# A change to a kernel

A Trainium2 kernel in Tile. Each change is traced through the code before it is run; then its result is given, and at the end why.

## The inputs

From the reference program:

~~~python
D_MODEL = 1024
BATCH = 1
SEQ = 256
DEPTH = 2
CHUNK = 64
Q_BLOCK = 128
EPS = 1e-6
A_HEADS = 8
A_NOPE = 64
A_ROPE = 32
A_VDIM = 64
A_QLORA = 256
A_KVLORA = 128
ROPE_THETA = 10000.0
B_HEADS = 4
B_DIM = 64
POOL_WINDOWS = (2, 4, 8, 16)
POOL_CH = 64
A_WIDTH = A_HEADS * A_VDIM
B_WIDTH = B_HEADS * B_DIM
C_WIDTH = len(POOL_WINDOWS) * POOL_CH
D_MIX = A_WIDTH + B_WIDTH + C_WIDTH
A_IN = A_QLORA + A_KVLORA + A_ROPE
B_IN = 3 * B_WIDTH
D_IN = A_IN + B_IN + C_WIDTH
N_GROUPS = 4
EXPERTS_PER_GROUP = 8
TOP_K_INNER = 2
D_EXPERT = 256
kernel_name = 'hybrid_mla_stickbreak_pool_hmoe'
_drawn_inputs = setup_inputs
def setup_inputs(seed: int = 0) -> dict:
    key = jax.random.key(seed)
    ks = jax.random.split(key, 20)
    L, D = DEPTH, D_MODEL
    def nrm(k, shape, fan_in):
        return jax.random.normal(k, shape, jnp.float32) * (fan_in ** -0.5)
    def gain(k, shape):
        return 1.0 + 0.02 * jax.random.normal(k, shape, jnp.float32)
    return {
        'x': jax.random.normal(ks[0], (BATCH, SEQ, D), jnp.float32),
        'norm1_g': gain(ks[1], (L, D)),
        'w_in': nrm(ks[2], (L, D, D_IN), D),
        'q_norm_g': gain(ks[3], (L, A_QLORA)),
        'w_uq': nrm(ks[4], (L, A_QLORA, A_HEADS * (A_NOPE + A_ROPE)), A_QLORA),
        'kv_norm_g': gain(ks[5], (L, A_KVLORA)),
        'w_ukv': nrm(ks[6], (L, A_KVLORA, A_HEADS * (A_NOPE + A_VDIM)), A_KVLORA),
        'pool_w': nrm(ks[7], (L, len(POOL_WINDOWS), POOL_CH, POOL_CH), POOL_CH),
        'pool_scale': gain(ks[8], (L, C_WIDTH)),
        'w_out': nrm(ks[9], (L, D_MIX, D), D_MIX),
        'norm2_g': gain(ks[10], (L, D)),
        'w_group': nrm(ks[11], (L, D, N_GROUPS), D),
        'b_group': 0.01 * jax.random.normal(ks[12], (L, N_GROUPS), jnp.float32),
        'w_expert': nrm(ks[13], (L, D, N_GROUPS * EXPERTS_PER_GROUP), D),
        'b_expert': 0.01 * jax.random.normal(ks[14], (L, N_GROUPS * EXPERTS_PER_GROUP), jnp.float32),
        'w_gate': nrm(ks[15], (L, N_GROUPS, EXPERTS_PER_GROUP, D, D_EXPERT), D),
        'w_up': nrm(ks[16], (L, N_GROUPS, EXPERTS_PER_GROUP, D, D_EXPERT), D),
        'w_down': nrm(ks[17], (L, N_GROUPS, EXPERTS_PER_GROUP, D_EXPERT, D), D_EXPERT),
        'final_g': gain(ks[18], (D,)),
    }
def setup_inputs(seed=0):
    import zlib
    import numpy as np
    out = dict(_drawn_inputs(seed))
    spreads = {}
    factors = {'q_norm_g': 8.0, 'kv_norm_g': 2.823, 'b_group': 3.026, 'final_g': 8.481, 'b_expert': 3.218}
    for name, (base, spread) in spreads.items():
        noise = np.random.default_rng([zlib.crc32(name.encode()), seed]).standard_normal(out[name].shape)
        drawn = base * np.exp(spread * noise) if base else spread * noise
        out[name] = __import__('jax').numpy.asarray(drawn.astype(out[name].dtype))
    for name, factor in factors.items():
        out[name] = (out[name] * factor).astype(out[name].dtype)
    return out
~~~

## The kernel

This version passes the check below.

~~~python
from collections import deque
from contextlib import ExitStack
import numpy as np
import concourse.bass as bass
import concourse.tile as tile
from concourse import mybir
F32 = mybir.dt.float32
I32 = mybir.dt.int32
U32 = mybir.dt.uint32
AF = mybir.ActivationFunctionType
OP = mybir.AluOpType
AX = mybir.AxisListType
L, S, D = 2, 256, 1024
NH, NE, CAP = 8, 32, 32
WIN = (2, 4, 8, 16)
EPS = 1e-6
BIG = 1e30
NSLOT = 22
NV = 57
TAIL = 4
SM_UK, SM_UV, SM_PW, SM_RT = 0, 512, 1024, 1280
class Ring:
    def __init__(self, nc, pool, n):
        self.nc = nc
        self.slots = [pool.tile([128, 2048], F32, name=f"ring{i}") for i in range(n)]
        self.idle = deque(range(n))
        self.reserve = 0
        self.stream = deque()
        self.live = {}
    def pump(self):
        while self.stream and len(self.idle) > self.reserve:
            name, src = self.stream.popleft()
            i = self.idle.popleft()
            self.nc.sync.dma_start(self.slots[i][:src.shape[0], :src.shape[1]], src)
            self.live[name] = i
            while self.stream and callable(self.stream[0]):
                self.stream.popleft()()
    def take(self, name):
        i = self.idle.popleft()
        self.reserve = max(0, self.reserve - 1)
        self.live[name] = i
        return self.slots[i]
    def get(self, name):
        return self.slots[self.live[name]]
    def drop(self, *names, hold=0):
        self.idle.extend(self.live.pop(n) for n in names)
        self.reserve += hold
        self.pump()
def v3(t, a, b, c0=0):
    return t[:, c0:c0 + a * b].rearrange("p (a b) -> p a b", a=a)
class Net:
    def __init__(self, tc, ctx, a):
        self.tc, self.nc, self.a = tc, tc.nc, a
        nc = self.nc
        big = ctx.enter_context(tc.tile_pool(name="big", bufs=1))
        cst = ctx.enter_context(tc.tile_pool(name="cst", bufs=1))
        self.sm = ctx.enter_context(tc.tile_pool(name="sm", bufs=2))
        psp = ctx.enter_context(tc.tile_pool(name="ps", bufs=1, space=bass.MemoryType.PSUM))
        ctx.enter_context(tc.manual_schedule())
        self.ps = psp.tile([128, 8, 512], F32, name="ps")
        self.x = big.tile([128, 2, D], F32, name="x")
        self.ss, self.xq = None, {}
        self.ring = r = Ring(nc, big, NSLOT)
        def load_x(q):
            return lambda: nc.sync.dma_start(self.x[:, :, q * 256:q * 256 + 256], a["x"][q])
        def w(l, k, *idx):
            for i in idx:
                r.stream.append((f"{k}{i}.{l}", a[k][l, i]))
        def we(l, g, *idx):
            for i in idx:
                r.stream.append((f"we{g * 12 + i}.{l}", a["we"][(l * 8 + g) * 12 + i]))
        load_x(0)()
        for k, q in (("wa", 1), ("wqk", 2)):
            w(0, k, 0)
            r.stream.append(load_x(q))
        r.stream.append(load_x(3))
        w(0, "wa", 1)
        w(0, "wqk", 1)
        for l in range(L):
            w(l, "wvu", 0, 1)
            r.stream.append((f"uq.{l}", a["uq"][l]))
            r.stream.append((f"sm.{l}", a["small"][l]))
            w(l, "wo", 3, 2, 0, 1)
            for g in range(8 - TAIL):
                we(l, g, *range(12))
            for g in range(8 - TAIL, 8):
                we(l, g, *range(8))
            for q in range(4):
                for g in range(8 - TAIL, 8):
                    we(l, g, 8 + q)
                if l + 1 < L:
                    w(l + 1, ("wa", "wqk", "wa", "wqk")[q], q // 2)
        r.stream.append(("fg", a["fg"]))
        r.reserve = 7
        c = lambda n, *s, dt=F32: cst.tile([128, *s], dt, name=n)
        self.vec = c("vec", L, NV)
        nc.scalar.dma_start(self.vec, a["vec"])
        self.tq = c("tq", 2, 256)
        self.tk = c("tk", 2, 64)
        self.band = c("band", 4, 160)
        self.mask = c("mask", 384)
        self.ident, self.ones, self.nones = c("ident", 128), c("ones", 128), c("nones", 128)
        self.ntri, self.lower = c("ntri", 128), c("lower", 128)
        self.iota, self.half = c("iota", 32), c("half", 4)
        g = nc.gpsimd
        g.memset(self.ones, 1.0)
        g.memset(self.nones, -1.0)
        g.memset(self.half, -0.5)
        g.affine_select(self.ident, self.ones, pattern=[[1, 128]], compare_op=OP.is_equal, fill=0.0,
                        base=0, channel_multiplier=-1)
        r.pump()
        g.affine_select(self.ntri, self.nones, pattern=[[-1, 128]], compare_op=OP.is_ge, fill=0.0,
                        base=0, channel_multiplier=1)
        g.affine_select(self.lower, self.ones, pattern=[[1, 128]], compare_op=OP.is_gt, fill=0.0,
                        base=0, channel_multiplier=-1)
        nc.scalar.dma_start(self.tk, a["tk"])
        nc.scalar.dma_start(self.tq[64:128, 0], a["tq"])
        nc.scalar.dma_start(self.tq[0:64, 1], a["tq"])
        g.memset(self.tq[0:64, 0], 96.0 ** -0.5)
        g.memset(self.tq[64:128, 1], 96.0 ** -0.5)
        g.memset(self.mask, 0.0)
        g.memset(self.mask[0:64, 64:128], -BIG)
        g.memset(self.mask[0:64, 320:384], -BIG)
        g.iota(self.iota, pattern=[[1, 32]], base=0, channel_multiplier=0,
               allow_small_or_imprecise_dtypes=True)
        nc.scalar.dma_start(self.band, a["band"])
    def mm(self, out, lhsT, rhs, start, stop):
        self.nc.tensor.matmul(out, lhsT, rhs, start=start, stop=stop, skip_group_check=True)
    def tr(self, out, in_):
        self.nc.tensor.transpose(out, in_, self.ident)
    def ev(self, eng, out, in_, scale=None):
        nc = self.nc
        if eng == "a":
            nc.scalar.activation(out, in_, AF.Copy, scale=1.0 if scale is None else scale)
        elif scale is None:
            nc.vector.tensor_copy(out, in_)
        else:
            nc.vector.tensor_scalar(out, in_, scale, None, op0=OP.mult)
    def squares(self, q, junk, engines="aa"):
        if q == 0:
            self.ss = self.sm.tile([128, 2, 4], F32, name="ss")
        for t in range(2):
            xs, acc = self.x[:, t, q * 256:q * 256 + 256], self.ss[:, t, q:q + 1]
            if engines[t] == "a":
                self.nc.scalar.activation(junk[:, t * 256:t * 256 + 256], xs, AF.Square, accum_out=acc)
            else:
                self.nc.vector.scalar_tensor_tensor(junk[:, t * 256:t * 256 + 256], xs, 1.0, xs, op0=OP.mult,
                                                    op1=OP.mult, accum_out=acc)
    def inv_rms(self, name):
        nc = self.nc
        s = self.sm.tile([128, 2], F32, name="s")
        r = self.sm.tile([128, 2], F32, name=name)
        nc.vector.tensor_reduce(s, self.ss, axis=AX.X, op=OP.add)
        nc.vector.tensor_scalar(s, s, 1.0 / D, EPS, op0=OP.mult, op1=OP.add)
        nc.gpsimd.tensor_tensor(r, s, self.half[:, 0:2], op=OP.pow)
        return r
    def transpose_x(self, xT, q, gain, bank):
        b = self.ps[:, bank]
        for i in range(2):
            for t in range(2):
                k = 2 * q + i
                self.tr(b[:, i * 256 + t * 128:i * 256 + t * 128 + 128], self.x[:, t, k * 128:k * 128 + 128])
        for i in range(2):
            self.ev("av"[i], xT[:, 2 * q + i], b[:, i * 256:i * 256 + 256], gain[:, 2 * q + i:2 * q + i + 1])
    def arrive(self, l, q):
        if q == 0:
            self.xT, self.cw = v3(self.ring.take("xT"), 8, 256), self.ring.take("cw")
        self.transpose_x(self.xT, q, self.vec[:, l, 0:8], 3)
        self.squares(q, self.cw)
    def project_in(self, l, q, part):
        ps, xv, mm = self.ps, self.xT, self.mm
        for i in range(2):
            k = 2 * q + i
            if part < 2:
                w = v3(self.ring.get(f"wa{k // 4}.{l}"), 4, 416)[:, k % 4]
                mm(ps[:, 4 + part, 0:416], xv[:, k, part * 128:part * 128 + 128], w, k == 0, k == 7)
            else:
                w = v3(self.ring.get(f"wqk{k // 4}.{l}"), 4, 512)[:, k % 4]
                for b in (2 * part - 4, 2 * part - 3):
                    mm(ps[:, b // 2, b % 2 * 256:b % 2 * 256 + 256], w[:, b * 128:b * 128 + 128], xv[:, k],
                       k == 0 and b % 2 == 0, k == 7)
        if q % 2 and part == 1:
            self.ring.drop(f"wa{q // 2}.{l}")
        if q % 2 and part == 3:
            self.ring.drop(f"wqk{q // 2}.{l}")
    def mixers(self, l):
        nc, ps, ring, vec = self.nc, self.ps, self.ring, self.vec
        sm, mm, ev, tr = self.sm, self.mm, self.ev, self.tr
        V, A, G = nc.vector, nc.scalar, nc.gpsimd
        nc.scalar.preload_act_table_set("natural_log_exp_and_others")
        xv, cw = self.xT, self.cw
        r1 = self.inv_rms("r1")
        dg = v3(cw, 2, 128, 1024)
        for t in range(2):
            V.tensor_scalar(dg[:, t], self.ident, r1[:, t:t + 1], None, op0=OP.mult)
        for t in range(2):
            mm(ps[:, 3, t * 128:t * 128 + 128], self.ones, dg[:, t], True, True)
        bw = ring.take("bw")
        rb, qk, dT = v3(bw, 2, 256), v3(bw, 4, 256, 512), v3(bw, 2, 256, 1536)
        A.activation(rb[:, 0], ps[:, 3, 0:256], AF.Copy, scale=0.125)
        A.activation(rb[:, 1], ps[:, 3, 0:256], AF.Copy)
        sq, s2 = sm.tile([128, 2, 2], F32, name="sq"), sm.tile([128, 2, 2], F32, name="s2")
        for t in range(2):
            A.activation(cw[:, 0:256], ps[:, 4 + t, 0:256], AF.Square, scale=r1[:, t:t + 1],
                         accum_out=sq[:, t, 0:1])
            A.activation(cw[:, 256:384], ps[:, 4 + t, 256:384], AF.Square, scale=r1[:, t:t + 1],
                         accum_out=sq[:, t, 1:2])
        V.tensor_scalar(sq[:, :, 0], sq[:, :, 0], 1.0 / 256, EPS, op0=OP.mult, op1=OP.add)
        V.tensor_scalar(sq[:, :, 1], sq[:, :, 1], 1.0 / 128, EPS, op0=OP.mult, op1=OP.add)
        G.tensor_tensor(s2, sq, self.half.rearrange("p (a b) -> p a b", a=2), op=OP.pow)
        V.tensor_tensor(s2, s2, r1[:, :, None].to_broadcast([128, 2, 2]), op=OP.mult)
        cn, krot = v3(cw, 2, 384), v3(cw, 2, 128, 768)
        cqT, ckT = v3(cw, 2, 256, 1024), cw[:, 1536:1792]
        kt = v3(cw, 4, 32, 1792)
        for t in range(2):
            p = ps[:, 4 + t]
            V.tensor_scalar(cn[:, t, 0:256], p[:, 0:256], s2[:, t, 0:1], None, op0=OP.mult)
            A.activation(cn[:, t, 256:384], p[:, 256:384], AF.Copy, scale=s2[:, t, 1:2])
            r = r1[:, t:t + 1]
            V.scalar_tensor_tensor(kt[:, 2 * t], p[:, 384:416], r, self.tk[:, t, 0:32], op0=OP.mult, op1=OP.mult)
            V.scalar_tensor_tensor(kt[:, 2 * t + 1, 0:16], p[:, 400:416], r, self.tk[:, t, 32:48],
                                   op0=OP.mult, op1=OP.mult)
            V.scalar_tensor_tensor(kt[:, 2 * t + 1, 16:32], p[:, 384:400], r, self.tk[:, t, 48:64],
                                   op0=OP.mult, op1=OP.mult)
            V.tensor_tensor(krot[:, t].rearrange("p (a b) -> p a b", a=4),
                            kt[:, 2 * t, None, :].to_broadcast([128, 4, 32]),
                            kt[:, 2 * t + 1, None, :].to_broadcast([128, 4, 32]), op=OP.add)
        for b in range(2):
            V.tensor_tensor(qk[:, 2 * b:2 * b + 2], v3(ps[:, b], 2, 256),
                            rb[:, b:b + 1].to_broadcast([128, 2, 256]), op=OP.mult)
        vt = ring.take("vt")
        va, vu = v3(vt, 2, 512), v3(vt, 2, 512, 1024)
        w = [v3(ring.get(f"wvu{i}.{l}"), 4, 512) for i in range(2)]
        def values_in(t):
            for k in range(8):
                mm(ps[:, 6 + t], xv[:, k, t * 128:t * 128 + 128], w[k // 4][:, k % 4], k == 0, k == 7)
        values_in(0)
        for t in range(2):
            for j in range(2):
                tr(ps[:, 4, j * 256 + t * 128:j * 256 + t * 128 + 128], cn[:, t, j * 128:j * 128 + 128])
            tr(ps[:, 5, t * 128:t * 128 + 128], cn[:, t, 256:384])
            tr(ps[:, 5, 256 + t * 128:256 + t * 128 + 128], krot[:, t])
        kT = ring.take("kT")
        kv = v3(kT, 8, 256)
        for j in range(2):
            ev("v", cqT[:, j], ps[:, 4, j * 256:j * 256 + 256], vec[:, l, 16 + j:17 + j])
        ev("v", ckT, ps[:, 5, 0:256], vec[:, l, 18:19])
        ev("a", kv[64:128, 0::2], ps[64:128, 5, None, 256:512].to_broadcast([64, 4, 256]))
        ev("a", kv[0:64, 1::2], ps[0:64, 5, None, 256:512].to_broadcast([64, 4, 256]))
        zb = ps[:, 0:4]
        for h in range(4):
            r, j = slice(64 * (h % 2), 64 * (h % 2) + 64), h // 2
            mm(zb[:, h, 0:256], qk[r, 2 + j, 0:128], qk[r, j], True, True)
            mm(zb[:, h, 256:384], qk[r, 2 + j, 128:256], qk[r, j, 128:256], False, True)
        az, sp = ring.take("az"), ring.take("sp")
        az, sp = v3(az, 4, 384), v3(sp, 4, 384)
        for h in (0, 2):
            hs = slice(h, h + 2)
            A.activation(az[:, hs], zb[:, hs, 0:384], AF.Abs)
            A.activation(az[:, hs], az[:, hs], AF.Exp, scale=-1.0)
            A.activation(az[:, hs], az[:, hs], AF.Ln, bias=1.0)
        for h in range(0, 4):
            V.scalar_tensor_tensor(sp[:, h], zb[:, h, 0:384], 0.0, az[:, h], op0=OP.max, op1=OP.add)
            d = sp[:, h].rearrange("p (b q) -> p b q", b=3)[:, 0::2]
            G.affine_select(d, d, pattern=[[0, 2], [1, 128]], compare_op=OP.is_gt, fill=0.0, base=0,
                            channel_multiplier=-1)
        ev("a", vu[:, 0], ps[:, 6], r1[:, 0:1])
        values_in(1)
        ev("a", vu[:, 1], ps[:, 7], r1[:, 1:2])
        ring.drop(f"wvu0.{l}", f"wvu1.{l}", "xT", hold=3)
        qT = ring.take("qT")
        qv = v3(qT, 8, 256)
        uq = ring.get(f"uq.{l}").rearrange("p (r h c) -> p r h c", r=2, h=8)
        small = ring.get(f"sm.{l}")
        for j in range(4):
            b = ps[:, 4 + j % 2]
            for e in range(2):
                for rc in range(2):
                    mm(b[:, e * 256:e * 256 + 256], uq[:, rc, 2 * j + e], cqT[:, rc], rc == 0, rc == 1)
            V.tensor_tensor(qv[:, 2 * j:2 * j + 2], v3(b, 2, 256), self.tq, op=OP.mult)
        ring.drop(f"uq.{l}")
        for j in range(2):
            b = ps[:, 6 + j]
            for e in range(2):
                c = SM_UK + (2 * j + e) * 128
                mm(b[:, e * 256:e * 256 + 256], small[:, c:c + 128], ckT, True, True)
            ev("a", kv[0:64, 4 * j:4 * j + 4:2], v3(b, 2, 256)[0:64])
            ev("v", kv[64:128, 4 * j + 1:4 * j + 4:2], v3(b, 2, 256)[64:128])
        for t in range(2):
            mm(ps[:, 4 + t], ckT[:, t * 128:t * 128 + 128], small[:, SM_UV:SM_UV + 512], True, True)
            ev("av"[t], va[:, t], ps[:, 4 + t])
        ring.drop("cw")
        for h in range(4):
            mm(zb[:, h, 0:384], self.ntri, sp[:, h], False, False)
            mm(zb[:, h, 128:256], self.nones, sp[:, h, 256:384], False, True)
        for h in (0, 2):
            A.activation(sp[:, h:h + 2], zb[:, h:h + 2, 0:384], AF.Exp)
        for h in range(4):
            d = sp[:, h].rearrange("p (b q) -> p b q", b=3)[:, 0::2]
            G.affine_select(d, d, pattern=[[0, 2], [1, 128]], compare_op=OP.is_gt, fill=0.0, base=0,
                            channel_multiplier=-1)
        mx = ring.take("mx")
        mv = v3(mx, 8, 256)
        for wi in range(4):
            o = ps[64 * (wi % 2):64 * (wi % 2) + 64, 6, wi // 2 * 256:wi // 2 * 256 + 256]
            u0, u1 = (vu[:, t, 256 + wi * 64:320 + wi * 64] for t in range(2))
            bd = self.band[:, wi]
            mm(o[:, 0:128], u0, bd[:, 0:128], True, True)
            mm(o[:, 144:256], u1, bd[:, 16:128], True, True)
            mm(o[:, 128:144], u1, bd[:, 144:160], True, False)
            mm(o[:, 128:144], u0, bd[:, 128:144], False, True)
        ev("v", dT, v3(ps[:, 6], 2, 256))
        for j in range(2):
            mm(ps[:, 7, j * 256:j * 256 + 256], small[:, SM_PW + j * 128:SM_PW + j * 128 + 128], dT[:, j], True, True)
        for j in range(2):
            ev("a", mv[:, 6 + j], ps[:, 7, j * 256:j * 256 + 256], vec[:, l, 19 + j:20 + j])
        pw = v3(ring.take("pw"), 5, 384)
        mxm, sums = sm.tile([128, 8, 2], F32, name="mxm"), sm.tile([128, 8, 2], F32, name="sums")
        def scores(h):
            b, s = ps[:, 4 + h % 2], pw[:, h % 3]
            mm(b[:, 0:128], qv[:, h, 0:128], kv[:, h, 0:128], True, True)
            mm(b[:, 128:384], qv[:, h, 128:256], kv[:, h], True, True)
            V.tensor_tensor(s, b[:, 0:384], self.mask, op=OP.add)
            V.tensor_reduce(mxm[:, h, 0:1], s[:, 0:128], axis=AX.X, op=OP.max, negate=True)
            V.tensor_reduce(mxm[:, h, 1:2], s[:, 128:384], axis=AX.X, op=OP.max, negate=True)
            A.activation(s[:, 0:128], s[:, 0:128], AF.Exp, bias=mxm[:, h, 0:1], accum_out=sums[:, h, 0:1])
            A.activation(s[:, 128:384], s[:, 128:384], AF.Exp, bias=mxm[:, h, 1:2], accum_out=sums[:, h, 1:2])
            V.reciprocal(sums[:, h], sums[:, h])
            V.tensor_scalar(s[:, 0:128], s[:, 0:128], sums[:, h, 0:1], None, op0=OP.mult)
            V.tensor_scalar(s[:, 128:384], s[:, 128:384], sums[:, h, 1:2], None, op0=OP.mult)
        def turn(h):
            s = pw[:, h % 3]
            for j in range(3):
                tr(ps[:, 6, j * 128:j * 128 + 128], s[:, j * 128:j * 128 + 128])
            ev("a", pw[:, 3 + h % 2], ps[:, 6, 0:384])
        def values(o, h, v, p):
            r = slice(64 * (h % 2), 64 * (h % 2) + 64)
            c = slice(h * 64, h * 64 + 64)
            mm(o[r, 0:256], v[:, 0, c], p[:, 0:256], True, False)
            mm(o[r, 128:256], v[:, 1, c], p[:, 256:384], False, True)
        scores(0)
        scores(1)
        for h in range(4):
            values(ps[:, 7, h // 2 * 256:h // 2 * 256 + 256], h, vu, sp[:, h])
        ev("a", mv[:, 4:6], v3(ps[:, 7], 2, 256))
        ring.drop("az", "sp", "bw", hold=2)
        po = ps[:, 0:4]
        def project(c, first=False, last=False):
            w = v3(ring.get(f"wo{c // 2}.{l}"), 2, 1024)[:, c % 2]
            for t in range(2):
                for n in range(2):
                    mm(po[:, 2 * t + n], mv[:, c, t * 128:t * 128 + 128], w[:, n * 512:n * 512 + 512], first, last)
            if c % 2:
                ring.drop(f"wo{c // 2}.{l}")
        project(6, True)
        turn(0)
        scores(2)
        turn(1)
        scores(3)
        project(7)
        for j in range(4):
            for h in (2 * j, 2 * j + 1):
                values(ps[:, 7, 0:256], h, va, pw[:, 3 + h % 2])
            ev("a", mv[:, j], ps[:, 7, 0:256])
            if j < 3:
                for h in (2 * j + 2, 2 * j + 3):
                    turn(h)
                    if h + 2 < 8:
                        scores(h + 2)
                project((4, 5, 0)[j])
        project(1)
        project(2)
        w = v3(ring.get(f"wo1.{l}"), 2, 1024)[:, 1]
        for n in range(2):
            for t in range(2):
                mm(po[:, 2 * t + n], mv[:, 3, t * 128:t * 128 + 128], w[:, n * 512:n * 512 + 512], False, True)
                xs = self.x[:, t, n * 512:n * 512 + 512]
                V.tensor_tensor(xs, xs, po[:, 2 * t + n], op=OP.add)
        ring.drop("mx", "pw", "qT", "kT", "vt", f"wo1.{l}")
    def route(self, l):
        nc, ps, ring, vec, sm = self.nc, self.ps, self.ring, self.vec, self.sm
        V, A, G = nc.vector, nc.scalar, nc.gpsimd
        T = lambda n, *s: sm.tile([128, *s], F32, name=n, bufs=1)
        tt, bc = V.tensor_tensor, lambda ap, n: ap[:, :, None].to_broadcast([128, 2, n])
        hn, xT = ring.take("hn"), ring.take("x2")
        hv, xv = v3(hn, 2, D), v3(xT, 8, 256)
        wr = v3(ring.get(f"sm.{l}"), 8, 36, SM_RT)
        for q in range(4):
            self.transpose_x(xT=xv, q=q, gain=vec[:, l, 8:16], bank=4 + q % 2)
            self.squares(q, hn, "av")
            if q:
                for k in (2 * q - 2, 2 * q - 1):
                    self.mm(ps[0:36, 6, 0:256], wr[:, k], xv[:, k], k == 0, False)
        for k in (6, 7):
            self.mm(ps[0:36, 6, 0:256], wr[:, k], xv[:, k], False, k == 7)
        r2 = self.inv_rms("r2")
        lT = sm.tile([36, 256], F32, name="lT", bufs=1)
        self.ev("a", lT, ps[0:36, 6, 0:256])
        lg = T("lg", 2, 40)
        G.memset(lg[:, :, 4:8], -BIG)
        for t in range(2):
            self.nc.tensor.transpose(ps[:, 7, t * 64:t * 64 + 36], lT[:, t * 128:t * 128 + 128],
                                     self.ident[0:36, 0:36])
        for t in range(2):
            V.scalar_tensor_tensor(lg[:, t, 8:40], ps[:, 7, t * 64 + 4:t * 64 + 36], r2[:, t:t + 1],
                                   vec[:, l, 25:57], op0=OP.mult, op1=OP.add)
            V.scalar_tensor_tensor(lg[:, t, 0:4], ps[:, 7, t * 64:t * 64 + 4], r2[:, t:t + 1],
                                   vec[:, l, 21:25], op0=OP.mult, op1=OP.add)
        g8, gi, e8, ei = T("g8", 2, 8), sm.tile([128, 2, 8], U32, name="gi"), T("e8", 2, 8), sm.tile(
            [128, 2, 8], U32, name="ei")
        ne, em, h, sel, comb, pos = T("ne", 2, 4), T("em", 2, 32), T("h", 2, 2, 32), T("sel", 2, 32), T(
            "comb", 2, 32), T("pos", 2, 32)
        for t in range(2):
            V.max(g8[:, t], lg[:, t, 0:8])
        for t in range(2):
            V.max_index(gi[:, t], g8[:, t], lg[:, t, 0:8])
        tt(ne, self.iota[:, None, 0:4].to_broadcast([128, 2, 4]), bc(gi[:, :, 0], 4), op=OP.not_equal)
        for t in range(2):
            V.scalar_tensor_tensor(em[:, t].rearrange("p (g e) -> p g e", g=4),
                                   ne[:, t, :, None].to_broadcast([128, 4, 8]), -BIG,
                                   lg[:, t, 8:40].rearrange("p (g e) -> p g e", g=4), op0=OP.mult, op1=OP.add)
        for t in range(2):
            V.max(e8[:, t], em[:, t])
        for t in range(2):
            V.max_index(ei[:, t], e8[:, t], em[:, t])
        for j in range(2):
            tt(h[:, j], self.iota[:, None, :].to_broadcast([128, 2, 32]), bc(ei[:, :, j], 32), op=OP.is_equal)
        tt(sel, h[:, 0], h[:, 1], op=OP.add)
        for t in range(2):
            self.mm(ps[:, 4, t * 32:t * 32 + 32], self.lower, sel[:, t], True, t == 0)
        self.mm(ps[:, 4, 32:64], self.ones, sel[:, 0], False, True)
        for t in range(2):
            self.mm(ps[:, 5, 0:32], self.ones, sel[:, t], t == 0, t == 1)
        ns = T("ns", 2, 32)
        V.tensor_scalar(ns, sel, -1e4, 1e4, op0=OP.mult, op1=OP.add)
        tt(pos, ns, v3(ps[:, 4], 2, 32), op=OP.add)
        st = {}
        self.place(0, st, pos)
        self.ev("a", hv[:, 0], self.x[:, 0], r2[:, 0:1])
        self.ev("a", hv[:, 1], self.x[:, 1], r2[:, 1:2])
        ring.drop("x2", f"sm.{l}", hold=2)
        dl, ex, w = T("dl", 2, 5), T("ex", 2, 5), T("w", 2, 4)
        tt(dl[:, :, 0:4], lg[:, :, 0:4], bc(g8[:, :, 0], 4), op=OP.subtract)
        tt(dl[:, :, 4], e8[:, :, 1], e8[:, :, 0], op=OP.subtract)
        A.activation(ex, dl, AF.Exp)
        nc.scalar.preload_act_table_set("silu_and_others")
        V.tensor_reduce(w[:, :, 0], ex[:, :, 0:4], axis=AX.X, op=OP.add)
        V.tensor_scalar(w[:, :, 1], ex[:, :, 4], 1.0, None, op0=OP.add)
        V.reciprocal(w[:, :, 0:2], w[:, :, 0:2])
        tt(w[:, :, 2], w[:, :, 0], w[:, :, 1], op=OP.mult)
        tt(w[:, :, 3], w[:, :, 2], ex[:, :, 4], op=OP.mult)
        for j in range(2):
            tt(h[:, j], h[:, j], bc(w[:, :, 2 + j], 32), op=OP.mult)
        tt(comb, h[:, 0], h[:, 1], op=OP.add)
        cm = sm.tile([128, 1], F32, name="cm")
        flag = sm.tile([128, 1], I32, name="flag")
        V.tensor_reduce(cm, ps[:, 5, 0:32], axis=AX.X, op=OP.max)
        V.tensor_copy(flag, cm)
        return hv, comb, pos, flag, st
    def place(self, g, st, pos):
        d = self.sm.tile([128, 2, 128], F32, name="d")
        for t in range(2):
            self.nc.vector.tensor_tensor(d[:, t].rearrange("p (e s) -> p e s", e=4),
                                         self.iota[:, None, :].to_broadcast([128, 4, 32]),
                                         pos[:, t, 4 * g:4 * g + 4, None].to_broadcast([128, 4, 32]),
                                         op=OP.is_equal)
        st[g] = [d]
    def experts(self, l, routed):
        nc, ps, ring, vec, sm, mm = self.nc, self.ps, self.ring, self.vec, self.sm, self.mm
        V, A, G = nc.vector, nc.scalar, nc.gpsimd
        hv, comb, pos, flag, st = routed
        tail = {}
        def gather(g):
            wk = ring.take(f"g{g}")
            xs = v3(wk, 8, 128)
            d = st[g][0]
            for n in range(2):
                for k in range(4 * n, 4 * n + 4):
                    for t in range(2):
                        mm(ps[:, n, k % 4 * 128:k % 4 * 128 + 128], hv[:, t, k * 128:k * 128 + 128], d[:, t],
                           t == 0, t == 1)
                V.tensor_tensor(xs[:, 4 * n:4 * n + 4], v3(ps[:, n], 4, 128),
                                vec[:, l, 8 + 4 * n:12 + 4 * n, None].to_broadcast([128, 4, 128]), op=OP.mult)
            for t in range(2):
                d4 = d[:, t].rearrange("p (e s) -> p e s", e=4)
                G.tensor_tensor(d4, d4, comb[:, t, 4 * g:4 * g + 4, None].to_broadcast([128, 4, 32]), op=OP.mult)
            st[g] += [xs, wk[:, 1024:2048]]
        def hidden(g):
            xs = st[g][1]
            for hf in range(2):
                w = [v3(ring.get(f"we{g * 12 + hf * 4 + j}.{l}"), 4, 512) for j in range(4)]
                for k in range(4):
                    for j in range(4):
                        mm(ps[32 * j:32 * j + 32, 2], xs[:, hf * 4 + k, 32 * j:32 * j + 32], w[j][:, k],
                           hf == 0 and k == 0, hf == 1 and k == 3)
                for j in range(4):
                    ring.drop(f"we{g * 12 + hf * 4 + j}.{l}")
            h = sm.tile([128, 256], F32, name="h", bufs=1)
            A.activation(h, ps[:, 2, 0:256], AF.Silu)
            V.tensor_tensor(h, h, ps[:, 2, 256:512], op=OP.mult)
            st[g].append(h)
        def turn(g, out):
            d, h = st[g][0], st[g][3]
            for t in range(2):
                self.tr(ps[:, 3, 256 + t * 128:256 + t * 128 + 128], d[:, t])
            for c in range(2):
                self.tr(ps[:, 3, c * 128:c * 128 + 128], h[:, c * 128:c * 128 + 128])
            V.tensor_copy(out, ps[:, 3])
            return out[:, 0:256], out[:, 256:512]
        def down(g, q, hT, out):
            w = ring.get(f"we{g * 12 + 8 + q}.{l}").rearrange("p (e c n) -> p e c n", e=4, c=2)
            for c in range(2):
                for j in range(4):
                    mm(out[32 * j:32 * j + 32], hT[:, c * 128 + 32 * j:c * 128 + 32 * j + 32], w[:, j, c],
                       c == 0, c == 1)
        def whole(g):
            ys = st[g][2]
            hT, dT = turn(g, sm.tile([128, 512], F32, name="hT"))
            for q in range(4):
                down(g, q, hT, ps[:, 4 + q // 2, q % 2 * 256:q % 2 * 256 + 256])
                if q % 2:
                    n = q // 2
                    self.ev("av"[n], ys[:, n * 512:n * 512 + 512], ps[:, 4 + n])
            ring.drop(*(f"we{g * 12 + 8 + q}.{l}" for q in range(4)))
            for t in range(2):
                for n in range(2):
                    mm(ps[:, 6 + n], dT[:, t * 128:t * 128 + 128], ys[:, n * 512:n * 512 + 512], True, True)
                    xs = self.x[:, t, n * 512:n * 512 + 512]
                    V.tensor_tensor(xs, xs, ps[:, 6 + n], op=OP.add)
            ring.drop(f"g{g}", hold=1)
        gather(0)
        for g in range(8):
            if g == 2:
                ring.reserve += 5
            if g == 8 - TAIL:
                tw = ring.take("tail")
            hidden(g)
            if g + 1 < 8:
                self.place(g + 1, st, pos)
                gather(g + 1)
            if g < 8 - TAIL:
                whole(g)
            else:
                i = g - 8 + TAIL
                tail[g] = turn(g, tw[:, i * 512:i * 512 + 512])
                ring.drop(f"g{g}", hold=1)
            if g == 3:
                self.overflow(l, routed)
        ring.drop("hn")
        nc.scalar.preload_act_table_set("natural_log_exp_and_others")
        for q in range(4):
            o, prev = v3(ps[:, 6], 2, 256), None
            def scatter(g, ys):
                for t in range(2):
                    mm(o[:, t], tail[g][1][:, t * 128:t * 128 + 128], ys, g == 8 - TAIL and t == 0, g == 7)
            for i, g in enumerate(range(8 - TAIL, 8)):
                b = ps[:, (2, 7)[i % 2], 0:256]
                down(g, q, tail[g][0], b)
                ring.drop(f"we{g * 12 + 8 + q}.{l}", hold=(i == 3 and l + 1 < L))
                ys = sm.tile([128, 256], F32, name="ys", bufs=2)
                self.ev("av"[i % 2], ys, b)
                if prev:
                    scatter(*prev)
                prev = (g, ys)
                if q and l + 1 < L:
                    self.project_in(l + 1, q - 1, i)
            scatter(*prev)
            xs = self.x[:, :, q * 256:q * 256 + 256]
            V.tensor_tensor(xs, xs, o, op=OP.add)
            if l + 1 < L:
                self.arrive(l + 1, q)
            else:
                self.leave(q)
        ring.drop("tail", hold=l + 1 < L)
        if l + 1 < L:
            for i in range(4):
                self.project_in(l + 1, 3, i)
    def overflow(self, l, routed):
        nc, ps, ring, mm = self.nc, self.ps, self.ring, self.mm
        V, A, we = nc.vector, nc.scalar, self.a["we"]
        hv, comb, pos, flag, _ = routed
        names = ("ohT", "og0", "og1", "od", "om")
        hT, g0, g1, dn, om = (ring.take(n) for n in names)
        hx, cw = v3(hT, 8, 256), v3(om, 2, 32)
        wd = dn.rearrange("p (q c n) -> p q c n", q=4, c=2)
        hd, fT, tmp = v3(om, 2, 256, 64), v3(om, 2, 256, 576), v3(om, 2, 32, 1088)
        count = nc.values_load(flag[0:1, 0:1], min_val=0, max_val=S)
        with self.tc.If(count > CAP):
            V.tensor_scalar(cw, pos, CAP - 0.5, None, op0=OP.is_ge)
            V.tensor_tensor(cw, cw, comb, op=OP.mult)
            for k in range(8):
                for t in range(2):
                    self.tr(ps[:, k % 2, t * 128:t * 128 + 128], hv[:, t, k * 128:k * 128 + 128])
                self.ev("av"[k % 2], hx[:, k], ps[:, k % 2, 0:256], self.vec[:, l, 8 + k:9 + k])
            with self.tc.For_i(0, 96, 12) as e0:
                for j in range(4):
                    for w, o in ((g0, j), (g1, 4 + j)):
                        nc.sync.dma_start(w, we[bass.ds(e0 + (l * 96 + o), 1)].rearrange("o p c -> (o p) c"))
                    for q in range(4):
                        nc.sync.dma_start(dn[:, q * 512:q * 512 + 512],
                                          we[bass.ds(e0 + (l * 96 + 8 + q), 1), :, j * 512:j * 512 + 512]
                                          .rearrange("o p c -> (o p) c"))
                    for t in range(2):
                        for k in range(8):
                            mm(ps[:, t], hx[:, k, t * 128:t * 128 + 128], v3((g0, g1)[k // 4], 4, 512)[:, k % 4],
                               k == 0, k == 7)
                        A.activation(hd[:, t], ps[:, t, 0:256], AF.Silu)
                        V.scalar_tensor_tensor(hd[:, t], hd[:, t], cw[:, t, j:j + 1], ps[:, t, 256:512],
                                               op0=OP.mult, op1=OP.mult)
                        for c in range(2):
                            self.tr(ps[:, 3, c * 256 + t * 128:c * 256 + t * 128 + 128],
                                    hd[:, t, c * 128:c * 128 + 128])
                    V.tensor_copy(fT, v3(ps[:, 3], 2, 256))
                    for t in range(2):
                        for n in range(2):
                            for c in range(2):
                                mm(ps[:, 4 + 2 * t + n], fT[:, c, t * 128:t * 128 + 128],
                                   wd[:, 2 * n:2 * n + 2, c], c == 0, c == 1)
                            xs = self.x[:, t, n * 512:n * 512 + 512]
                            V.tensor_tensor(xs, xs, ps[:, 4 + 2 * t + n], op=OP.add)
                V.tensor_copy(tmp[:, :, 0:28], cw[:, :, 4:32])
                V.tensor_copy(cw[:, :, 0:28], tmp[:, :, 0:28])
        ring.drop(*names, hold=1)
    def leave(self, q):
        nc, ps = self.nc, self.ps
        if q == 0:
            self.fb, self.y = self.ring.take("fb"), v3(self.ring.take("y"), 2, D)
            fg = self.ring.get("fg")
            for n in range(2):
                self.mm(ps[:, n], self.ones[0:1, :], fg[0:1, n * 512:n * 512 + 512], True, True)
                nc.scalar.activation(self.fb[:, n * 512:n * 512 + 512], ps[:, n], AF.Copy)
        c = slice(q * 256, q * 256 + 256)
        self.squares(q, self.fb[:, 1024:2048])
        nc.vector.tensor_tensor(self.y[:, :, c], self.x[:, :, c],
                                self.fb[:, None, c].to_broadcast([128, 2, 256]), op=OP.mult)
    def finish(self):
        nc, y = self.nc, self.y
        r = self.inv_rms("r3")
        for t in range(2):
            self.ev("va"[t], y[:, t], y[:, t], r[:, t:t + 1])
            (nc.sync, nc.scalar)[t].dma_start(self.a["out"][t], y[:, t])
def build(tc, a):
    with ExitStack() as ctx:
        n = Net(tc, ctx, a)
        n.arrive(0, 0)
        for q in range(4):
            if q < 3:
                n.arrive(0, q + 1)
            for i in range(4):
                n.project_in(0, q, i)
        for l in range(L):
            n.mixers(l)
            n.experts(l, n.route(l))
        n.finish()
def layout(x, norm1_g, w_in, q_norm_g, w_uq, kv_norm_g, w_ukv, pool_w, pool_scale, w_out, norm2_g, w_group,
           b_group, w_expert, b_expert, w_gate, w_up, w_down, final_g):
    o = {"x": x.reshape(2, 128, 4, 256).transpose(2, 1, 0, 3)}
    w = w_in.reshape(L, 2, 4, 128, 1440).transpose(0, 1, 3, 2, 4)
    o["wa"] = w[..., 0:416].reshape(L, 2, 128, 1664)
    o["wqk"] = w[..., 416:928].reshape(L, 2, 128, 2048)
    o["wvu"] = w[..., 928:1440].reshape(L, 2, 128, 2048)
    u = w_uq.reshape(L, 2, 128, NH, 96).transpose(0, 2, 1, 3, 4)
    nope, rope = u[..., 0:64], u[..., 64:96]
    swap = np.concatenate([rope[..., 16:], rope[..., :16]], -1)
    uq = np.concatenate([nope, rope, swap], -1)
    uq[:, :, :, 1::2] = np.concatenate([rope, swap, nope], -1)[:, :, :, 1::2]
    o["uq"] = uq.reshape(L, 128, 2048)
    kv = w_ukv.reshape(L, 128, NH, 128)
    pw = np.zeros((L, 128, 2, 128), np.float32)
    for i in range(4):
        s = slice(64 * (i % 2), 64 * (i % 2) + 64)
        pw[:, s, i // 2, s] = pool_w[:, i]
    rt = np.concatenate([w_group, w_expert], -1).reshape(L, 8, 128, 36).transpose(0, 2, 1, 3)
    o["small"] = np.concatenate([kv[..., :64].reshape(L, 128, 512), kv[..., 64:].reshape(L, 128, 512),
                                 pw.reshape(L, 128, 256), rt.reshape(L, 128, 288)], -1)
    wo = w_out.reshape(L, 4, 2, 128, D).transpose(0, 1, 3, 2, 4)
    o["wo"] = wo.reshape(L, 4, 128, 2048)
    gu = np.concatenate([w_gate.reshape(L, 8, 4, 2, 4, 128, 256), w_up.reshape(L, 8, 4, 2, 4, 128, 256)], -1)
    gu = gu.transpose(0, 1, 3, 2, 5, 4, 6).reshape(L, 8, 8, 128, 2048)
    dn = w_down.reshape(L, 8, 4, 2, 128, 4, 256).transpose(0, 1, 5, 4, 2, 3, 6).reshape(L, 8, 4, 128, 2048)
    o["we"] = np.concatenate([gu, dn], 2).reshape(L * 96, 128, 2048)
    cols = lambda v, n: v.reshape(L, n, 128).transpose(2, 0, 1)
    rows = lambda v: np.broadcast_to(v[None], (128,) + v.shape)
    o["vec"] = np.concatenate([cols(norm1_g, 8), cols(norm2_g, 8), cols(q_norm_g, 2), cols(kv_norm_g, 1),
                               cols(pool_scale, 2), rows(b_group), rows(b_expert)], -1)
    o["fg"] = final_g.reshape(1, D)
    inv = np.float32(10000.0) ** (-np.arange(0, 32, 2, dtype=np.float32) / np.float32(32))
    ang = np.arange(S, dtype=np.float32)[:, None] * inv[None, :]
    c, s = np.cos(ang), np.sin(ang)
    trig = np.concatenate([c, c, -s, s], -1)
    o["tk"] = trig.reshape(2, 128, 64).transpose(1, 0, 2)
    o["tq"] = trig.T * np.float32(96.0 ** -0.5)
    band = np.zeros((128, 4, 160), np.float32)
    p, q = np.arange(128)[:, None], np.arange(144)[None, :]
    for i, n in enumerate(WIN):
        inside = (q >= p) & (q < p + n)
        flat = inside * np.float32(1.0 / n) - (q == p)
        band[:, i, 0:144] = inside / np.minimum(q + 1, n) - (q == p)
        band[:, i, 144:160] = flat[:, 0:16]
    o["band"] = band
    return {k: np.ascontiguousarray(v, dtype=np.float32) for k, v in o.items()}
def kernel(**inputs):
    import concourse.bacc as bacc
    from concourse.bass_utils import run_bass_kernel_spmd
    arrays = layout(**{k: np.asarray(v) for k, v in inputs.items()})
    nc = bacc.Bacc("TRN2", target_bir_lowering=False, num_devices=1)
    a = {k: nc.dram_tensor("in_" + k, v.shape, F32, kind="ExternalInput").ap() for k, v in arrays.items()}
    a["out"] = nc.dram_tensor("out", (2, 128, D), F32, kind="ExternalOutput").ap()
    with tile.TileContext(nc) as tc:
        build(tc, a)
    r = run_bass_kernel_spmd(nc, [{"in_" + k: v for k, v in arrays.items()}], core_ids=[0])
    return np.asarray(r.results[0]["out"]).reshape(1, S, D)
~~~

## The check

Each version is built for the chip and then run in the instruction-level simulator with its race detector on. The run must end, and the outputs must be finite and agree with the reference within bounds. A version can fail by a data race, a semaphore race, a deadlock, NaN or inf, wrong values, a read of memory that it has not written, or a refusal by the build. The simulator fills memory that was never written with NaN and refuses most reads of bytes that still belong to an earlier tile. Tile gives a tile its slot at its first write; tiles of one tag take their slots in the order in which the code first writes them, while other ready work may be reordered; a deadlock over slots is found when the kernel is built.

## Change 1, to the kernel above

~~~diff
--- before.py
+++ after.py
@@ -90,11 +90,13 @@
                     we(l, g, 8 + q)
                 if l + 1 < L:
                     w(l + 1, ("wa", "wqk", "wa", "wqk")[q], q // 2)
-        r.stream.append(("fg", a["fg"]))
+                elif q == 0:
+                    r.stream.append(("fg", a["fg"]))
         r.reserve = 7
         c = lambda n, *s, dt=F32: cst.tile([128, *s], dt, name=n)
         self.vec = c("vec", L, NV)
         nc.scalar.dma_start(self.vec, a["vec"])
+        nc.scalar.preload_act_table_set("natural_log_exp_and_others")
         self.tq = c("tq", 2, 256)
         self.tk = c("tk", 2, 64)
         self.band = c("band", 4, 160)
@@ -113,9 +115,9 @@
                         base=0, channel_multiplier=1)
         g.affine_select(self.lower, self.ones, pattern=[[1, 128]], compare_op=OP.is_gt, fill=0.0,
                         base=0, channel_multiplier=-1)
-        nc.scalar.dma_start(self.tk, a["tk"])
-        nc.scalar.dma_start(self.tq[64:128, 0], a["tq"])
-        nc.scalar.dma_start(self.tq[0:64, 1], a["tq"])
+        g.dma_start(self.tk, a["tk"])
+        g.dma_start(self.tq[64:128, 0], a["tq"])
+        g.dma_start(self.tq[0:64, 1], a["tq"])
         g.memset(self.tq[0:64, 0], 96.0 ** -0.5)
         g.memset(self.tq[64:128, 1], 96.0 ** -0.5)
         g.memset(self.mask, 0.0)
@@ -123,7 +125,7 @@
         g.memset(self.mask[0:64, 320:384], -BIG)
         g.iota(self.iota, pattern=[[1, 32]], base=0, channel_multiplier=0,
                allow_small_or_imprecise_dtypes=True)
-        nc.scalar.dma_start(self.band, a["band"])
+        g.dma_start(self.band, a["band"])
     def mm(self, out, lhsT, rhs, start, stop):
         self.nc.tensor.matmul(out, lhsT, rhs, start=start, stop=stop, skip_group_check=True)
     def tr(self, out, in_):
@@ -247,11 +249,14 @@
         ev("v", ckT, ps[:, 5, 0:256], vec[:, l, 18:19])
         ev("a", kv[64:128, 0::2], ps[64:128, 5, None, 256:512].to_broadcast([64, 4, 256]))
         ev("a", kv[0:64, 1::2], ps[0:64, 5, None, 256:512].to_broadcast([64, 4, 256]))
+        values_in(1)
         zb = ps[:, 0:4]
-        for h in range(4):
-            r, j = slice(64 * (h % 2), 64 * (h % 2) + 64), h // 2
-            mm(zb[:, h, 0:256], qk[r, 2 + j, 0:128], qk[r, j], True, True)
-            mm(zb[:, h, 256:384], qk[r, 2 + j, 128:256], qk[r, j, 128:256], False, True)
+        for j in range(2):
+            for k in range(2):
+                for h in (2 * j, 2 * j + 1):
+                    r = slice(64 * (h % 2), 64 * (h % 2) + 64)
+                    mm(zb[:, h, (0, 256)[k]:(256, 384)[k]], qk[r, 2 + j, k * 128:k * 128 + 128],
+                       qk[r, j, k * 128:256], k == 0, True)
         az, sp = ring.take("az"), ring.take("sp")
         az, sp = v3(az, 4, 384), v3(sp, 4, 384)
         for h in (0, 2):
@@ -265,7 +270,6 @@
             G.affine_select(d, d, pattern=[[0, 2], [1, 128]], compare_op=OP.is_gt, fill=0.0, base=0,
                             channel_multiplier=-1)
         ev("a", vu[:, 0], ps[:, 6], r1[:, 0:1])
-        values_in(1)
         ev("a", vu[:, 1], ps[:, 7], r1[:, 1:2])
         ring.drop(f"wvu0.{l}", f"wvu1.{l}", "xT", hold=3)
         qT = ring.take("qT")
@@ -299,23 +303,6 @@
             d = sp[:, h].rearrange("p (b q) -> p b q", b=3)[:, 0::2]
             G.affine_select(d, d, pattern=[[0, 2], [1, 128]], compare_op=OP.is_gt, fill=0.0, base=0,
                             channel_multiplier=-1)
-        mx = ring.take("mx")
-        mv = v3(mx, 8, 256)
-        for wi in range(4):
-            o = ps[64 * (wi % 2):64 * (wi % 2) + 64, 6, wi // 2 * 256:wi // 2 * 256 + 256]
-            u0, u1 = (vu[:, t, 256 + wi * 64:320 + wi * 64] for t in range(2))
-            bd = self.band[:, wi]
-            mm(o[:, 0:128], u0, bd[:, 0:128], True, True)
-            mm(o[:, 144:256], u1, bd[:, 16:128], True, True)
-            mm(o[:, 128:144], u1, bd[:, 144:160], True, False)
-            mm(o[:, 128:144], u0, bd[:, 128:144], False, True)
-        ev("v", dT, v3(ps[:, 6], 2, 256))
-        for j in range(2):
-            mm(ps[:, 7, j * 256:j * 256 + 256], small[:, SM_PW + j * 128:SM_PW + j * 128 + 128], dT[:, j], True, True)
-        for j in range(2):
-            ev("a", mv[:, 6 + j], ps[:, 7, j * 256:j * 256 + 256], vec[:, l, 19 + j:20 + j])
-        pw = v3(ring.take("pw"), 5, 384)
-        mxm, sums = sm.tile([128, 8, 2], F32, name="mxm"), sm.tile([128, 8, 2], F32, name="sums")
         def scores(h):
             b, s = ps[:, 4 + h % 2], pw[:, h % 3]
             mm(b[:, 0:128], qv[:, h, 0:128], kv[:, h, 0:128], True, True)
@@ -328,6 +315,25 @@
             V.reciprocal(sums[:, h], sums[:, h])
             V.tensor_scalar(s[:, 0:128], s[:, 0:128], sums[:, h, 0:1], None, op0=OP.mult)
             V.tensor_scalar(s[:, 128:384], s[:, 128:384], sums[:, h, 1:2], None, op0=OP.mult)
+        mx = ring.take("mx")
+        mv = v3(mx, 8, 256)
+        for wi in range(4):
+            o = ps[64 * (wi % 2):64 * (wi % 2) + 64, 6, wi // 2 * 256:wi // 2 * 256 + 256]
+            u0, u1 = (vu[:, t, 256 + wi * 64:320 + wi * 64] for t in range(2))
+            bd = self.band[:, wi]
+            mm(o[:, 0:128], u0, bd[:, 0:128], True, True)
+            mm(o[:, 144:256], u1, bd[:, 16:128], True, True)
+            mm(o[:, 128:144], u1, bd[:, 144:160], True, False)
+            mm(o[:, 128:144], u0, bd[:, 128:144], False, True)
+        ev("v", dT, v3(ps[:, 6], 2, 256))
+        pw = v3(ring.take("pw"), 5, 384)
+        mxm, sums = sm.tile([128, 8, 2], F32, name="mxm"), sm.tile([128, 8, 2], F32, name="sums")
+        scores(0)
+        scores(1)
+        for j in range(2):
+            mm(ps[:, 7, j * 256:j * 256 + 256], small[:, SM_PW + j * 128:SM_PW + j * 128 + 128], dT[:, j], True, True)
+        for j in range(2):
+            ev("a", mv[:, 6 + j], ps[:, 7, j * 256:j * 256 + 256], vec[:, l, 19 + j:20 + j])
         def turn(h):
             s = pw[:, h % 3]
             for j in range(3):
@@ -338,8 +344,6 @@
             c = slice(h * 64, h * 64 + 64)
             mm(o[r, 0:256], v[:, 0, c], p[:, 0:256], True, False)
             mm(o[r, 128:256], v[:, 1, c], p[:, 256:384], False, True)
-        scores(0)
-        scores(1)
         for h in range(4):
             values(ps[:, 7, h // 2 * 256:h // 2 * 256 + 256], h, vu, sp[:, h])
         ev("a", mv[:, 4:6], v3(ps[:, 7], 2, 256))
@@ -385,22 +389,26 @@
         hn, xT = ring.take("hn"), ring.take("x2")
         hv, xv = v3(hn, 2, D), v3(xT, 8, 256)
         wr = v3(ring.get(f"sm.{l}"), 8, 36, SM_RT)
+        def logits(q):
+            for p in range(2):
+                self.mm(ps[64 * p:64 * p + 36, 6, 0:256], wr[:, 2 * q + p], xv[:, 2 * q + p], q == 0, q == 3)
         for q in range(4):
             self.transpose_x(xT=xv, q=q, gain=vec[:, l, 8:16], bank=4 + q % 2)
             self.squares(q, hn, "av")
             if q:
-                for k in (2 * q - 2, 2 * q - 1):
-                    self.mm(ps[0:36, 6, 0:256], wr[:, k], xv[:, k], k == 0, False)
-        for k in (6, 7):
-            self.mm(ps[0:36, 6, 0:256], wr[:, k], xv[:, k], False, k == 7)
+                logits(q - 1)
+        logits(3)
         r2 = self.inv_rms("r2")
-        lT = sm.tile([36, 256], F32, name="lT", bufs=1)
-        self.ev("a", lT, ps[0:36, 6, 0:256])
+        lT = sm.tile([128, 256], F32, name="lT", bufs=1)
+        self.ev("a", lT[0:36], ps[0:36, 6, 0:256])
+        self.ev("v", lT[64:100], ps[64:100, 6, 0:256])
         lg = T("lg", 2, 40)
         G.memset(lg[:, :, 4:8], -BIG)
         for t in range(2):
-            self.nc.tensor.transpose(ps[:, 7, t * 64:t * 64 + 36], lT[:, t * 128:t * 128 + 128],
-                                     self.ident[0:36, 0:36])
+            for p in range(2):
+                r = slice(64 * p, 64 * p + 36)
+                self.mm(ps[:, 7, t * 64:t * 64 + 36], lT[r, t * 128:t * 128 + 128], self.ident[r, 64 * p:64 * p + 36],
+                        p == 0, p == 1)
         for t in range(2):
             V.scalar_tensor_tensor(lg[:, t, 8:40], ps[:, 7, t * 64 + 4:t * 64 + 36], r2[:, t:t + 1],
                                    vec[:, l, 25:57], op0=OP.mult, op1=OP.add)
@@ -426,11 +434,8 @@
         for j in range(2):
             tt(h[:, j], self.iota[:, None, :].to_broadcast([128, 2, 32]), bc(ei[:, :, j], 32), op=OP.is_equal)
         tt(sel, h[:, 0], h[:, 1], op=OP.add)
-        for t in range(2):
-            self.mm(ps[:, 4, t * 32:t * 32 + 32], self.lower, sel[:, t], True, t == 0)
+        self.mm(ps[:, 4, 0:64], self.lower, sel.rearrange("p a b -> p (a b)"), True, False)
         self.mm(ps[:, 4, 32:64], self.ones, sel[:, 0], False, True)
-        for t in range(2):
-            self.mm(ps[:, 5, 0:32], self.ones, sel[:, t], t == 0, t == 1)
         ns = T("ns", 2, 32)
         V.tensor_scalar(ns, sel, -1e4, 1e4, op0=OP.mult, op1=OP.add)
         tt(pos, ns, v3(ps[:, 4], 2, 32), op=OP.add)
@@ -452,11 +457,7 @@
         for j in range(2):
             tt(h[:, j], h[:, j], bc(w[:, :, 2 + j], 32), op=OP.mult)
         tt(comb, h[:, 0], h[:, 1], op=OP.add)
-        cm = sm.tile([128, 1], F32, name="cm")
-        flag = sm.tile([128, 1], I32, name="flag")
-        V.tensor_reduce(cm, ps[:, 5, 0:32], axis=AX.X, op=OP.max)
-        V.tensor_copy(flag, cm)
-        return hv, comb, pos, flag, st
+        return hv, comb, pos, sel, st
     def place(self, g, st, pos):
         d = self.sm.tile([128, 2, 128], F32, name="d")
         for t in range(2):
@@ -468,7 +469,7 @@
     def experts(self, l, routed):
         nc, ps, ring, vec, sm, mm = self.nc, self.ps, self.ring, self.vec, self.sm, self.mm
         V, A, G = nc.vector, nc.scalar, nc.gpsimd
-        hv, comb, pos, flag, st = routed
+        hv, comb, pos, sel, st = routed
         tail = {}
         def gather(g):
             wk = ring.take(f"g{g}")
@@ -544,8 +545,14 @@
                 i = g - 8 + TAIL
                 tail[g] = turn(g, tw[:, i * 512:i * 512 + 512])
                 ring.drop(f"g{g}", hold=1)
+            if g == 1:
+                cm, flag = sm.tile([128, 1], F32, name="cm"), sm.tile([128, 1], I32, name="flag")
+                for t in range(2):
+                    mm(ps[:, 3, 0:32], self.ones, sel[:, t], t == 0, t == 1)
+                V.tensor_reduce(cm, ps[:, 3, 0:32], axis=AX.X, op=OP.max)
+                V.tensor_copy(flag, cm)
             if g == 3:
-                self.overflow(l, routed)
+                self.overflow(l, hv, comb, pos, flag)
         ring.drop("hn")
         nc.scalar.preload_act_table_set("natural_log_exp_and_others")
         for q in range(4):
@@ -575,10 +582,9 @@
         if l + 1 < L:
             for i in range(4):
                 self.project_in(l + 1, 3, i)
-    def overflow(self, l, routed):
+    def overflow(self, l, hv, comb, pos, flag):
         nc, ps, ring, mm = self.nc, self.ps, self.ring, self.mm
         V, A, we = nc.vector, nc.scalar, self.a["we"]
-        hv, comb, pos, flag, _ = routed
         names = ("ohT", "og0", "og1", "od", "om")
         hT, g0, g1, dn, om = (ring.take(n) for n in names)
         hx, cw = v3(hT, 8, 256), v3(om, 2, 32)
~~~

### Trace

1. Hunks in order.
- a: the "fg" load moves into the last layer's tail loop, after the q=0 expert slabs; ring slot order only.
- b: an extra ScalarE table preload after the `vec` DMA.
- c: `tk`, `tq`, `band` loads move from the ScalarE queue to the GpSimd queue.
- d: `values_in(1)` (bank 7) moves ahead of the zb matmuls; the zb loop is reordered over banks 0-3.
- e: `scores(0)`, `scores(1)` (banks 4, 5, slot "pw") move ahead of the pool-weight matmuls (bank 7).
- f: router logits split into partitions 0:36 and 64:100 of bank 6; `lT` grows to 128 partitions; the transpose becomes two accumulating matmuls into bank 7.
- g: the two `lower` matmuls merge into one over bank 4 columns 0:64; the count in bank 5 goes.
- h: `cm`, `flag` move into `experts` at g == 1, bank 3; `sel` is passed along; `overflow` gets a new signature.

2. Hunk a. Is "fg" live when `leave(0)` calls `ring.get("fg")`, and do `take("fb")` and `take("y")` find idle slots? For l=1 the stream ends: four q=0 slabs, fg, then twelve slabs. Before, fg came last and was already live at `leave(0)`, since the passing code gets it there; so the whole stream had been pumped by then. The set of entries is the same, so the same count is pumped and the same number of slots stays idle. fg is merely loaded earlier. Closed by the count.

3. Hunks b, c. The preload touches no buffer. The GpSimd DMAs are fp32 to fp32 plain copies. `g.dma_start(self.tq[64:128, 0], ...)` and `g.memset(self.tq[0:64, 0], ...)` write disjoint partitions, likewise for index 1. Tile orders the readers in `mixers` behind these writes. Nothing collides.

4. Hunk d, `values_in(1)`. It writes `ps[:, 7]` from `xv` and `w`, both live until `ring.drop(f"wvu0.{l}", ..., "xT")`. Between the new place and `ev("a", vu[:, 1], ps[:, 7], ...)` only banks 0-3 and 6 are touched. The evacuation reads the full sum.

5. Hunk d, zb loop. j=0: k=0 gives h=0 (rows 0:64, bank 0, columns 0:256, start), h=1 (rows 64:128, bank 1, start); k=1 gives h=0 (bank 0, 256:384, rhs `qk[r, 0, 128:256]`), h=1 (bank 1). j=1 repeats on banks 2, 3. Each bank sees one row range only: bank h uses rows `64 * (h % 2)`. Start at k=0 clears the bank's bits, k=1 overwrites 256:384 and sets them, so the later `ntri` matmuls accumulate on 0:384 as before. Different row tiles go to different banks here, so this is clean.

6. Hunk e. `scores` reads `pw`, `mxm`, `sums` by closure; all three are bound before `scores(0)`. The takes keep their order (mx, then pw). Banks 4, 5 were last read by `ev("av"[t], va[:, t], ps[:, 4 + t])`. The pool matmuls use bank 7 and `dT` in "bw", which is dropped later. `values(ps[:, 7, ...])` still follows the `mv[:, 6 + j]` evacuations in program order. No value changes.

7. Hunk f, logits. q=0: p=0 writes partitions 0:36 with k=0, start; p=1 writes 64:100 with k=1, start. The first covers quadrants 0-1, the second quadrants 2-3. The Trainium skill, "PSUM — Partial Sum Buffer", states that a start clears bits only for the bank and the quadrants written, so the groups are independent. q=3 ends with k=6, 7. These are column tiles with K=128. Even k sum in the low half, odd k in the high half: correct.

8. Hunk f, evacuation. `self.ev("a", lT[0:36], ps[0:36, 6, ...])` and `self.ev("v", lT[64:100], ps[64:100, 6, ...])` read bank 6 from two engines in different quadrants; Tile serialises same-bank pairs of two engines in one tensor besides. Start partitions 0 and 64 are quadrant starts. Only rows 0:36 and 64:100 of `lT` are read later, and both are written. The SBUF allocation reserves the bytes on all partitions either way, so there is no growth.

9. Hunk f, the new matmuls. t=0, p=0: lhsT `lT[0:36, 0:128]`, rhs `ident[0:36, 0:36]`, output `ps[:, 7, 0:36]`, start. t=0, p=1: lhsT `lT[64:100, 0:128]`, rhs `ident[64:100, 64:100]`, the same output `ps[:, 7, 0:36]`, accumulate. t=1 repeats on columns 64:100. The arithmetic is right: the sum of both halves, transposed; the start at t=1 clears bits only, and columns 0:36 keep their data.

10. Are these two writes ordered? The Trainium skill, "TensorE: Matmul & The Clock Gate", states that the row tile follows the operands' start partition and that matmuls on distinct row groups run concurrently, starting a few ns apart. K=36 from partition 0 and K=36 from partition 64 are distinct row tiles. Both write all 128 partitions of bank 7, the same 36 columns, back to back on TensorE. The Trainium skill, "PSUM — Partial Sum Buffer", states that different row tiles may not access one bank at the same time, that software must synchronise them, and that this raises the collision error at four or more fp32 columns. Tile gives two TensorE instructions queue order only, which does not cover row tiles.

11. Does another wait separate them? p=0 at t=0 waits for the ScalarE evacuation, p=1 for the VectorE one, which Tile places behind the ScalarE read. That may delay p=1 in time, but it is no wait on the p=0 matmul's completion. The pair (t=0, p=1) then (t=1, p=0), and the pair within t=1, have all inputs ready, so they issue with nothing between them. The removed single transpose per t used row tile 0 only. In the passing code every bank run keeps one row tile: `values` and the pooling loop use full K with column tiles, and `leave` uses `ones[0:1]` alone. This is a new bank conflict on bank 7, on every schedule.

12. Hunk g. `sel` rearranged is [128, 64]; one start matmul writes 0:64 and sets those bits; `self.mm(ps[:, 4, 32:64], self.ones, sel[:, 0], False, True)` accumulates on 32:64. Same values as before. The removed bank 5 block carried no wait that others need.

13. Hunk h. At g == 1, `whole(1)` has copied `ps[:, 3]` out in `turn`; the count then writes 0:32, `cm` reads it, and `turn(2)` overwrites afterwards, with Tile ordering TensorE against VectorE. `sel` has `bufs=1` and is not rewritten until the next `route`; `h` is scaled in place but `sel` is a separate tile. `flag` is bound at g=1 before `overflow` at g=3. Sound.

14. Weighing. Steps 2-8, 12 and 13 close. Steps 10-11 leave one fault: matmuls from row tiles 0 and 64 writing bank 7 without a wait, first met in `route(0)`. Whether the builder refuses this at build time the Trainium skill does not say; the printed lines show an unordered PSUM bank access. The forecast is a data race in the form of a PSUM bank conflict on `ps[:, 7, t * 64:t * 64 + 36]`.

Verdict before the run: it fails with a data race (chance of passing: 17 in 100).

### Result

The version failed with a data race.

~~~text
PsumBankConflict: PSUM bank conflict (core 0): PE WRITE(ps_69) and the earlier PE WRITE(ps_69) both use PSUM bank 7, partitions 0-31, and nothing orders them: the earlier instruction is PE instruction #267 and engine PE is only synchronized with PE instructions through #266. PSUM collision: two Tensor Engine matmuls from different row tiles (stationary operands at SBUF partitions 0 and 64, tiling mode 64x128) write the same PSUM bank quadrant (partitions 0-127 and 0-127) without ordering. The PE array runs different row tiles of one tiling mode concurrently; on trn2 this is NRT error 1004 (PSUM_COLLISION) at 4 or more fp32 columns per matmul and silently wrong sums at 1-2 columns.
Prior Instruction I-625 :  PE Matmult wait:S[Activation_49]>=75 out=[dt.float32@ps_69_set+3584:[[4096, 128], [1, 36]]] in=[dt.float32@ident_101_set:[[128, 36], [1, 36]], dt.float32@lT_620_set:[[256, 36], [1, 128]]] start_tensor_calc=True stop_tensor_calc=False tile_size=(64, 128) tile_position=(0, 0) 
Current Instruction I-626 :  PE Matmult wait:S[DVE_49]>=101 out=[dt.float32@ps_69_set+3584:[[4096, 128], [1, 36]]] in=[dt.float32@ident_101_set+8256:[[128, 36], [1, 36]], dt.float32@lT_620_set+16384:[[256, 36], [1, 128]]] start_tensor_calc=False stop_tensor_calc=True tile_size=(64, 128) tile_position=(64, 0) 
~~~

## Trying a fix

Steps 10 and 11 found this fault: I-625 reads `lT` from partition 0 and I-626 from partition 64, both writing bank 7 columns 0:36, and PE is synchronized only through #266. A repair must supply one row tile for both accumulating matmuls; full K does so once the unwritten rows of `lT` hold zeros.

~~~diff
--- before.py
+++ after.py
@@ -401,4 +401,5 @@
         r2 = self.inv_rms("r2")
         lT = sm.tile([128, 256], F32, name="lT", bufs=1)
+        G.memset(lT, 0.0)
         self.ev("a", lT[0:36], ps[0:36, 6, 0:256])
         self.ev("v", lT[64:100], ps[64:100, 6, 0:256])
@@ -407,7 +408,6 @@
         for t in range(2):
             for p in range(2):
-                r = slice(64 * p, 64 * p + 36)
-                self.mm(ps[:, 7, t * 64:t * 64 + 36], lT[r, t * 128:t * 128 + 128], self.ident[r, 64 * p:64 * p + 36],
-                        p == 0, p == 1)
+                self.mm(ps[:, 7, t * 64:t * 64 + 36], lT[:, t * 128:t * 128 + 128],
+                        self.ident[:, 64 * p:64 * p + 36], p == 0, p == 1)
         for t in range(2):
             V.scalar_tensor_tensor(lg[:, t, 8:40], ps[:, 7, t * 64 + 4:t * 64 + 36], r2[:, t:t + 1],
~~~

All four matmuls now span partitions 0 to 127, so queue order suffices on bank 7. `ident[:, 0:36]` picks the even sums and `ident[:, 64:100]` the odd ones. The other rows of `lT` meet only zeros in `ident`, and the memset keeps NaN out of them. No tile grows. The memset adds one ordering, Pool before both evacuations, which Tile makes. What remains is a later fault that this one hid, such as in the moved count, or a routing choice changed by rounding. Chance of passing: 88 in 100.

The patched version passed the check.

The pass confirms that four full-height matmuls into bank 7 need only queue order, and that the outputs stay within bounds with the zero fill. It does not test any hunk alone, and the patched version was not run on a chip. The patch cures the fault. It gives up the overlap of the two row tiles, adds a Pool write before both evacuations, and keeps the split logits. One row tile for both matmuls is not the only possible repair, as the text before the run has it: a real ordering of the second matmul behind the completion of the first, or a separate bank for each row tile with the sum taken afterwards, would also meet the rule. Neither was run.

## Why change 1 failed

The rule comes from the message and from the PSUM page cited in step 10: two row tiles of one tiling mode must not write one bank and quadrant without ordering. The message and the skill page agree, so a chip is exposed wherever the writes overlap (not run). Before the change, one transpose per t, with operands from partition 0 only, kept both writes to bank 7 in a single row tile.

The trace in hindsight. The forecast was right. Step 10 decided it, with step 11 showing that the second matmul waits only for its evacuation. The result settles one doubt: the check flagged the first pair, at t=0, which step 11 thought might be delayed in time; the wait on the VectorE evacuation does not order the two TensorE writes, because that evacuation does not itself wait for the first matmul. No second fault showed.

To carry over. When a change splits a contraction into matmuls whose operands start at different SBUF partitions (here 0 and 64), check whether they write the same PSUM bank and quadrant with nothing but queue order between them, since TensorE queue order does not separate row tiles of one tiling mode. Full-height matmuls over zero-filled unused rows avoid the conflict, and so does a wait on the earlier matmul's completion or a separate bank for each row tile.
